# A change to a kernel

A Trainium2 kernel in raw Bass. Each change is traced through the code before it is run; then its result is given, and at the end why.

## The inputs

From the reference program:

~~~python
D_MODEL = 2048
BATCH = 1
SEQ = 256
DEPTH = 1
CHUNK = 64
Q_BLOCK = 128
SB_HEADS = 8
SB_HEAD_DIM = 128
D_SB = SB_HEADS * SB_HEAD_DIM
D_CONV = D_MODEL // 2
CONV_WIDTH = 31
D_FF = 4 * D_MODEL
EPS = 1e-6
IN_SPLITS = (D_SB, D_SB, D_SB, D_CONV, D_CONV, D_MODEL, D_MODEL)
D_IN = sum(IN_SPLITS)
MEM_LEN = 256
RMS_EPS = 1e-6
DN_HEAD_DIM = 128
DN_WIDTH = D_MODEL // 2
DN_HEADS = DN_WIDTH // DN_HEAD_DIM
DN_CONV = 4
DN_CHUNK = 64
RW_HEAD_DIM = 64
RW_WIDTH = D_MODEL - DN_WIDTH
RW_HEADS = RW_WIDTH // RW_HEAD_DIM
RW_DECAY_LORA = 64
RW_AAA_LORA = 64
RW_GATE_LORA = 128
RW_GN_EPS = 64e-5
DN_COLS = 4 * DN_WIDTH + 2 * DN_HEADS
RW_COLS = 3 * RW_WIDTH + RW_DECAY_LORA + RW_AAA_LORA + RW_GATE_LORA
IN_COLS = DN_COLS + RW_COLS
XA_HEADS = 4
XA_HEAD_DIM = 128
XA_WIDTH = XA_HEADS * XA_HEAD_DIM
FFN_HIDDEN = 4 * D_MODEL
_drawn_inputs = setup_inputs
def setup_inputs(seed=0):
    out = dict(first_inputs(seed))
    for name, value in second_inputs(seed + 1).items():
        if name != "x":
            out[name + "_2"] = value
    return out
def setup_inputs(seed=0):
    import zlib
    import numpy as np
    out = dict(_drawn_inputs(seed))
    spreads = {}
    factors = {'g_conv_ln': 3.865,
     'b_conv_ln': 4.654,
     'g_post_mix': 3.362,
     'g_pre_mlp': 3.772,
     'g_post_mlp': 4.06,
     'mix_norm_w_2': 4.854,
     'dn_norm_w_2': 64.0,
     'rw_w2_2': 64.0,
     'rw_a0_2': 5.393,
     'rw_a2_2': 5.964,
     'rw_k_k_2': 64.0,
     'rw_k_a_2': 8.0,
     'rw_ln_w_2': 175.908,
     'rw_ln_b_2': 200.0,
     'xa_norm_w_2': 42.911,
     'mem_norm_w_2': 43.053,
     'ffn_norm_w_2': 35.328,
     'final_norm_w_2': 21.082}
    for name, (base, spread) in spreads.items():
        noise = np.random.default_rng([zlib.crc32(name.encode()), seed]).standard_normal(out[name].shape)
        drawn = base * np.exp(spread * noise) if base else spread * noise
        out[name] = jnp.asarray(drawn.astype(out[name].dtype))
    for name, factor in factors.items():
        out[name] = (out[name] * factor).astype(out[name].dtype)
    return out
~~~

## The kernel

This version passes the check below. Parts that the changes do not touch are left out, as marked.

~~~python
from contextlib import ExitStack
import numpy as np
import concourse.bass as bass
from concourse import mybir
F32 = mybir.dt.float32
F32R = mybir.dt.float32r
ALU = mybir.AluOpType
ACT = mybir.ActivationFunctionType
AX = mybir.AxisListType
P = 128
T = 256
D = 2048
# ... lines 13 to 28 left out
    at, out = 0, {}
# ... lines 30 to 40 left out
HALF = P // 2
# ... lines 42 to 47 left out
    before = (i[:, None] < i[None, :]).astype(np.float32)
# ... lines 49 to 88 left out
    def at(self, name, r=0):
# ... lines 90 to 94 left out
    def wait(self, eng, name, r=0):
        eng.wait_ge(self.sem, self.at(name, r))
# ... lines 97 to 100 left out
def build_program(nc, a, out):
    plan = Plan()
    ctx = ExitStack()
    with ctx:
        base = 16640
        top = [base]
        def at(name, shape, dt, offset=None):
# ... lines 108 to 167 left out
        evacuated = sem("evacuated")
# ... lines 169 to 200 left out
        def run_blocks(eng, n, unroll, body, after=None, each=None):
# ... lines 202 to 272 left out
        def gemm_act(act, g, after=None, follows=None, each=None, left=0, after_first=False):
# ... lines 274 to 350 left out
        def gemm_dve(dve, g, after=None, follows=None, each=None, left=0):
# ... lines 352 to 375 left out
        def gemm_pe(pe, g, after=None, x_tiles=None, of=None, each=None, begun=0):
# ... lines 377 to 468 left out
        def mem_act(act, k):
            if not k:
                act.wait_ge(mem_in, 16)
                blocks_out(act, g_cvo)
# ... lines 473 to 526 left out
        def token_std_act(act, g, n):
            act.wait_ge(acc_first, BY_TOKEN.index(n) + 1)
            token_squares(g.blocks - 1, (0,))
            blocks_out(act, g)
# ... lines 531 to 604 left out
        def gained_rest_act(act, g, n, m, gain, follows):
            split_hi_one(act, follows, 2)
            blocks_out(act, g)
# ... lines 608 to 667 left out
        def y_rest_act(act, g, e, n, weight):
            if not e:
                act_link(nc.scalar.activation(small[:, 140:141], const("ones")[:, 0:1], ACT.Ln))
            blocks_out(act, g)
# ... lines 672 to 747 left out
        both = lambda name: const(name)[:, None, :].to_broadcast([P, 2, P])
        def att_pe(pe, m):
# ... lines 750 to 760 left out
            if m % 2 == 0:
# ... lines 762 to 765 left out
                else:
                    blocks_out(pe, g_qkv)
# ... lines 768 to 814 left out
                nc.vector.tensor_tensor(diag(la), diag(la), both("before"), ALU.mult).then_inc(att_sp, 1)
# ... lines 816 to 892 left out
        def blocks_out(eng, g):
            eng.wait_ge(evacuated, g.b0 + g.blocks + 2)
# ... lines 895 to 898 left out
        DQ, DK, DV, DZ, RR, RK, RV, RL, RG, GA, GB = 0, 8, 16, 24, 32, 40, 48, 56, 57, 58, 59
# ... lines 900 to 905 left out
        g_rv = Gemm(plan, "rw v", w2in, D, 4112 + 2048, 1024, xa, "normed", (work, RV, PAD), norm=4)
# ... lines 907 to 954 left out
        rw_xt = over("rw_xt", [P, 8, P], "xa", 12288)
        rw_mat = {n: over("rw_" + n, [P, 8, P], "xa", 16384 + 4096 * i) for i, n in enumerate(("ba", "ka", "br", "kr"))}
# ... lines 957 to 961 left out
        inv_dve = ["m0a", "m0b", "m1a", "u0a", "m1b", "u0b"]
# ... lines 963 to 966 left out
        LOW, HIGH = slice(0, HALF), slice(HALF, P)
        half4 = lambda n: ps[n][:, 0:T].rearrange("p (b c) -> p b c", b=4)
        pair4 = lambda n: p4[:, 2 * n:2 * n + 2, T:2 * T].rearrange("p x (b c) -> p x b c", b=4)
        swapped = ((LOW, HIGH), (HIGH, LOW))
        def inverse_pe(pe, S, r, upper, nm, xx, tt):
            last = LEVELS - 1
            for l in range(LEVELS):
                for s_, (n, four) in FOUR.items():
# ... lines 975 to 978 left out
                    for m in range(4):
                        if l == last:
                            ins = nc.tensor.matmul(half4(2 * n)[LOW, m], lhsT=upper[:, 4 * n + m], rhs=xx[LOW, n, 0, m],
# ... lines 982 to 994 left out
                for s_, (n, four) in FOUR.items():
                    S.act.wait(pe, f"t{l}{s_}", r)
                    for m in range(4):
                        if l == last:
                            ins = nc.tensor.matmul(half4(2 * n + 1)[LOW, m], lhsT=tt[LOW, 4 * n + m], rhs=xx[LOW, n, 1, m],
# ... lines 1000 to 1009 left out
        def inverse_act(act, S, r, xx, tt, xt):
            yield
            for l in range(1, LEVELS):
                h = slice(0, P) if l + 1 < LEVELS else LOW
# ... lines 1014 to 1027 left out
        def inverse_m0_dve(S, r, n_, nm):
            for s_, (n, four) in FOUR.items():
                S.first.done(nc.vector.tensor_tensor(nm[0][:, four], n_[:, four, LOW], mask(0), ALU.mult), f"m0{s_}", r)
# ... lines 1031 to 1036 left out
        def inverse_dve(dve, S, r, n_, nm, xx, xt):
            last = LEVELS - 1
            for l in range(LEVELS):
                for s_, (n, four) in FOUR.items():
                    S.pe.wait(dve, f"t{l}{s_}", r)
                    if l + 1 < last and not S.pool:
                        S.dve.done(nc.vector.tensor_tensor(nm[0][:, four], n_[:, four, LOW], mask(l + 1), ALU.mult),
# ... lines 1044 to 1049 left out
                for s_, (n, four) in FOUR.items():
# ... lines 1051 to 1054 left out
                    else:
                        ins = nc.vector.tensor_scalar(xt[LOW, four, HIGH], half4(2 * n + 1)[LOW], -1.0, None, ALU.mult)
# ... lines 1057 to 1158 left out
        def gates_act(act):
            blocks_out(act, g_gab)
# ... lines 1161 to 1177 left out
        def gates_dve(dve):
            blocks_out(dve, g_gab)
# ... lines 1180 to 1226 left out
        def dn_pe(pe, r):
# ... lines 1228 to 1265 left out
            yield from inverse_pe(pe, DN, r, dn_n[LOW, :, HIGH], [dn_nm], dn_xx, dn_tt)
# ... lines 1267 to 1328 left out
        def dn_dve(dve, r):
            H = 4 * r
            if not r:
                dve_link(nc.vector.memset(dn_xt[HIGH, :, LOW], 0.0))
# ... lines 1333 to 1341 left out
            nc.vector.tensor_tensor(dn_n[LOW], dn_n[LOW], quad(2)[LOW], ALU.mult)
            DN.dve.done(nc.vector.tensor_tensor(dn_n[HIGH, :, LOW], dn_n[HIGH, :, HIGH], quad(2)[HIGH, :, HIGH], ALU.mult),
# ... lines 1344 to 1425 left out
        lora_in, zeroed = sem("lora_in"), sem("zeroed")
# ... lines 1427 to 1539 left out
        def rwp_dve(dve):
# ... lines 1541 to 1590 left out
            inverse_m0_dve(RW, 0, rw_mat["ba"], rw_nm)
            inverse_x0_dve(dve, RW, 0, rw_nm, rw_xx)
            yield
        MATS = [("ba", rw_a, rw_kk), ("ka", work[:, RK:RK + 8, PAD:COLS], rw_kk), ("br", rw_a, work[:, RR:RR + 8, PAD:COLS]),
                ("kr", work[:, RK:RK + 8, PAD:COLS], work[:, RR:RR + 8, PAD:COLS])]
        RW = Trio("rw", inv_pe, [x for x in inv_dve if x[0] == "u"], inv_act,
                  [f"m{l}{s_}" for l in range(1, LEVELS - 1) for s_ in "ab"] + ["br"])
        RW.first = Steps(sem("rw_first"), ["m0a", "m0b"])
        rw_up = [x[LOW].rearrange("p a (b c) -> p (a b) c", c=HALF) for x in (sq, half)]
        RM = Trio("rw_mats", ["ba", "ka", "br", "kr"], ["ka", "kr"], ["ba", "up", "br"])
# ... lines 1601 to 1623 left out
        halves = (LOW, HIGH)
        def tail_values_pe(pe, r):
            ka, kr = rw_mat["ka"], rw_mat["kr"]
            RM.dve.wait(pe, "kr", r)
            if r < 3:
                RM.act.wait(pe, "up", r + 1)
            else:
                RM.act.wait(pe, "br", r)
            for p in range(2):
                for c in range(2):
                    for hh in (2 * p, 2 * p + 1):
                        nc.tensor.matmul(y_of(hh, c), lhsT=vtok(r, hh, c), rhs=kr[:, unit(hh, c)],
                                         start=(hh < 2 and not c), stop=False)
            for hh in range(4):
                for h in halves:
                    nc.tensor.matmul(r_of[1](hh)[h], lhsT=ka[:, unit(hh, 1), h], rhs=vtok(r, hh, 1), start=(hh < 2), stop=False)
            for hh in range(4):
                for h in halves:
                    ins = nc.tensor.matmul(r_of[0](hh)[h], lhsT=ka[:, unit(hh, 0), h], rhs=vtok(r, hh, 0), start=True,
                                           stop=True)
            RT.pe.done(ins, "r0", r)
        def tail_pe(pe, r):
            br = rw_mat["br"]
            RW.act.wait(pe, "xt", r)
            RW.dve.wait(pe, f"u{LEVELS - 1}b", r)
            RT.act.wait(pe, "r0", r)
            for hh in range(4):
                for h in halves:
                    ins = nc.tensor.matmul(sa_bank[h, hh * 64:(hh + 1) * 64], lhsT=rw_xt[:, unit(hh, 0), h],
# ... lines 1653 to 1671 left out
            for hh in range(4):
                for h in halves:
                    ins = nc.tensor.matmul(sa_bank[h, hh * 64:(hh + 1) * 64], lhsT=rw_xt[:, unit(hh, 1), h],
                                           rhs=rw_rh[:, head(hh)], start=True, stop=True)
            RT.pe.done(ins, "sa1", r)
            RW.pool.wait(pe, "br", r)
# ... lines 1678 to 1681 left out
            for hh in range(4):
                nc.tensor.matmul(y_of(hh, 0), lhsT=rw_sa[0][:, hh], rhs=br[:, unit(hh, 0)], start=False, stop=False)
            yield
            RT.act.wait(pe, "sa1", r)
            for hh in range(4):
                ins = nc.tensor.matmul(y_of(hh, 1), lhsT=rw_sa[1][:, hh], rhs=br[:, unit(hh, 1)], start=False, stop=(hh >= 2))
            RT.pe.done(ins, "y", r)
            yield
        def beside_pe(pe, r):
# ... lines 1691 to 1712 left out
            RM.dve.wait(pe, "ka", r)
            mat(pe, 3, r)
            yield
            if r < 3:
                RM.act.wait(pe, "br", r)
                mat(pe, 0, r + 1)
            yield
        def rw_pe(pe, r):
            if not r:
                RP.dve.wait(pe, "rho")
            else:
                RW.dve.wait(pe, f"u{LEVELS - 1}b", r - 1)
            RM.act.wait(pe, "up", r)
            beside = beside_pe(pe, r)
            for i, _ in enumerate(inverse_pe(pe, RW, r, rw_up[r % 2], rw_nm, rw_xx, rw_tt)):
# ... lines 1728 to 1732 left out
        def two_parts(copy, name, q):
            m = rw_mat[name]
            copy(m[0:64, :, :], q[0:64], slice(0, 64), slice(0, P))
            return copy(m[64:P, :, 64:P], q[64:P, :, 64:P], slice(64, P), slice(64, P))
        def ba_act(act, r, upper):
            ba, q = rw_mat["ba"], pgq(1) if r else quad(2)
            if not upper:
                RM.pe.wait(act, "ba", r)
                if r:
                    RW.pool.wait(act, f"m{LEVELS - 2}b", r - 1)
                    RW.first.wait(act, "m0b", r - 1)
                RM.act.done(nc.scalar.activation(ba[:, :, LOW], q[:, :, LOW], ACT.Copy), "ba", r)
            else:
                if r >= 2:
                    RW.pe.wait(act, f"t{LEVELS - 1}b", r - 2)
                RM.act.done(nc.scalar.activation(rw_up[r % 2], q[LOW, :, HIGH], ACT.Copy), "up", r)
        def tail_act(act, r):
            by_head = lambda c: (pg[:, 0, :, 0:P].rearrange("p a (b c) -> p a b c", b=2) if c else
                                 pg[:, 1, 1, 0:T].rearrange("p (a b c) -> p a b c", a=2, b=2))
            def rh(c):
                RT.pe.wait(act, f"r{c}", r)
                RT.act.done(nc.scalar.activation(rw_rh[:, :, :].rearrange("p (a b) c -> p a b c", a=2), by_head(c),
                                                 ACT.Copy, scale=-1.0), f"r{c}", r)
            def sa(c):
                RT.pe.wait(act, f"sa{c}", r)
                RT.act.done(nc.scalar.activation(rw_sa[c][:, :, :], sa_bank.rearrange("p (b c) -> p b c", b=4),
                                                 ACT.Copy), f"sa{c}", r)
            rh(0)
            yield
            sa(0)
            yield
            RT.pe.wait(act, "st", r)
            for j in range(2):
                ins = nc.scalar.activation(rw_st[:, j], st_bank[:, 64 * j:64 * j + 64], ACT.Copy,
                                           scale=fac[:, 2 * r + j:2 * r + j + 1])
            RT.act.done(ins, "st", r)
            yield
            rh(1)
            yield
            sa(1)
            yield
            RT.pe.wait(act, "y", r)
            RT.act.done(nc.scalar.activation(work[:, RR + 2 * r:RR + 2 * r + 2, PAD:COLS],
                                             y_bank.rearrange("p (j t) -> p j t", j=2), ACT.Copy), "y", r)
            yield
        TAIL_AT = (0, 1, 2, 3, 5)
        def rw_act(act, r, tails):
            for i, _ in enumerate(inverse_act(act, RW, r, rw_xx, rw_tt, rw_xt)):
                if r and i in TAIL_AT:
                    next(tails[r - 1])
                if not r and i in (2, 4):
                    name = "vt01" if i == 2 else "vt23"
                    RP.pe.wait(act, name)
                    RP.act.done(nc.scalar.activation(vt_of(i - 2, 2), pgq(0), ACT.Copy), name)
                if i == 7:
                    RM.pe.wait(act, "br", r)
                    RM.act.done(two_parts(lambda o, x, *_: nc.scalar.activation(o, x, ACT.Copy), "br", pgq(1)), "br", r)
                if i == 9 and r < 3:
                    ba_act(act, r + 1, False)
                    ba_act(act, r + 1, True)
                if i == 10:
                    next(tails[r])
            if r == 3:
                rest_of(tails[r])
        def rw_dve(dve, r):
            masked = lambda name: (lambda o, i, p_, c_: nc.vector.tensor_tensor(
                o, i, const(name)[p_, None, c_].to_broadcast([64, 8, c_.stop - c_.start]), ALU.mult))
            if r:
                RW.act.wait(dve, "xt", r - 1)
                inverse_x0_dve(dve, RW, r, rw_nm, rw_xx)
            for i, _ in enumerate(inverse_dve(dve, RW, r, rw_mat["ba"], rw_nm, rw_xx, rw_xt)):
                if not i and not r:
                    shift_dve(dve, g_rv, RV, v_shifted, 3)
                if i == 4 and not r:
                    RP.dve.done(nc.vector.tensor_tensor(rw_bn[:, 6:8], rw_bn[:, 6:8], rw_v[:, 6:8], ALU.mult), "bn3")
                if i == 6:
                    RM.pe.wait(dve, "ka", r)
                    RM.dve.done(two_parts(masked("before"), "ka", pgq(0)), "ka", r)
                if i == 8:
                    RM.pe.wait(dve, "kr", r)
                    RM.dve.done(two_parts(masked("incl"), "kr", pgq(0)), "kr", r)
                if i == 10 and r < 3:
                    RM.act.wait(dve, "ba", r + 1)
                    RW.pe.wait(dve, f"t{LEVELS - 3}b", r)
                    inverse_m0_dve(RW, r + 1, rw_mat["ba"], rw_nm)
            if r == 3:
                for j in range(8):
# ... lines 1820 to 1833 stand in the diff
                    elif r:
                        RW.pe.wait(pool, f"t{LEVELS - 2}{s_}", r - 1)
                    if l == 2:
                        RW.dve.wait(pool, f"u0{s_}", r)
                    RW.pool.done(nc.gpsimd.tensor_tensor(rw_nm[l % 2][:, four], rw_mat["ba"][:, four, LOW], mask(l),
                                                         ALU.mult), f"m{l}{s_}", r)
            RM.act.wait(pool, "br", r)
            br = rw_mat["br"]
            RW.pool.done(nc.gpsimd.tensor_tensor(br[:, :, :], br[:, :, :], const("incl")[:, None, :].to_broadcast([P, 8, P]),
                                                 ALU.mult), "br", r)
        RN = Trio("rwn", ["mean", "var", "gate"], ["mid", "y1", "y3", "y4", "lo"], ["sq", "ln", "root", "hi"])
        def rwn_pe(pe):
            RT.act.wait(pe, "y", 3)
            RN.pe.done(eight("ones_head", rw_r), "mean")
            yield from skip(2)
            RN.act.wait(pe, "sq")
            RN.pe.done(eight("ones_head", rw_v), "var")
            yield from skip(2)
            RN.act.wait(pe, "ln")
            pe.wait_ge(lora_in, 16 * 5)
            for j in range(8):
                ins = nc.tensor.matmul(all4[:, j], lhsT=rw_g2[:, j * P:(j + 1) * P], rhs=work[:, RG, PAD:COLS], start=True,
                                       stop=True)
            RN.pe.done(ins, "gate")
            yield
        def rwn_act(act):
            yield
            RN.dve.wait(act, "mid")
            RN.act.done(nc.scalar.activation(rw_v, rw_r, ACT.Square), "sq")
            yield from skip(2)
            RN.pe.wait(act, "var")
            RN.act.done(nc.scalar.activation(rw_a[:, :, :], all4, ACT.Ln, scale=1.0 / RW_D, bias=64e-5), "ln")
            RN.act.wait(act, "ln")
            RN.act.done(nc.scalar.activation(rw_a[:, :, :], rw_a[:, :, :], ACT.Exp, scale=-0.5), "root")
            yield from skip(6)
            RN.dve.wait(act, "y4")
            RN.act.done(nc.scalar.activation(xb[:, 8:16, 0:T], rw_r, ACT.Copy), "hi")
        def rwn_dve(dve):
            yield
            RN.pe.wait(dve, "mean")
            RN.dve.done(nc.vector.scalar_tensor_tensor(out=rw_r, in0=all4, scalar=-1.0 / RW_D, in1=rw_r, op0=ALU.mult,
                                                       op1=ALU.add), "mid")
            yield from skip(4)
            RN.act.wait(dve, "root")
            for j in range(8):
                y = work[:, RR + j, PAD:COLS]
                ins = nc.vector.scalar_tensor_tensor(out=y, in0=y, scalar=v2("rw_ln_w_2", j), in1=rw_a[:, j],
                                                     op0=ALU.mult, op1=ALU.mult)
            RN.dve.done(ins, "y1")
            yield
            RN.dve.wait(dve, "y1")
            RN.dve.done(nc.vector.tensor_tensor(rw_r, rw_r, rw_bn[:, :, :], ALU.add), "y3")
            yield
            RN.dve.wait(dve, "y3")
            RN.pe.wait(dve, "gate")
            RN.dve.done(nc.vector.tensor_tensor(rw_r, rw_r, all4, ALU.mult), "y4")
            yield from skip(3)
            RN.act.wait(dve, "hi")
            RN.dve.done(nc.vector.tensor_tensor(xb[:, 8:16, T:2 * T], rw_r, xb[:, 8:16, 0:T].bitcast(F32), ALU.subtract),
                        "lo")
        XA_ = Trio("xat", ["s0", "v", "p0", "s1", "o0", "p1", "o1"],
                   ["nmax0", "div0", "p0", "nmax1", "lo0", "div1", "p1", "lo1"],
                   ["exp0", "v", "exp1", "hi0", "hi1"])
        four = lambda q: slice(4 * q, 4 * q + 4)
        heads = lambda q: (2 * q, 2 * q + 1)
        xo_psum = lambda q: pg[:, 1, q].rearrange("p (h t) -> p h t", h=2)
        def scores_pe(pe, q):
            pe.wait_ge(evacuated, g_xq.b0 + q + 1 + 2)
            for h in heads(q):
                for m in range(2):
                    ins = nc.tensor.matmul(all4[:, 2 * h + m], lhsT=chunk(8 + h, m), rhs=work[:, h, PAD:COLS], start=True,
                                           stop=True)
            XA_.pe.done(ins, f"s{q}")
        def values_pe(pe):
            for n in range(8):
                ins = nc.tensor.transpose(p4[:, 2 + n // 4, (n % 4) * P:(n % 4 + 1) * P], chunk(4 + n // 2, n % 2),
                                          const("ident"))
            XA_.pe.done(ins, "v")
        def turn_pe(pe, q):
            XA_.dve.wait(pe, f"div{q}")
# ... lines 1914 to 2035 left out
        def _(pool):
# ... lines 2037 to 2049 left out
            blocks_out(pool, g_mv)
# ... lines 2051 to 2065 left out
        def _(act):
# ... lines 2067 to 2086 left out
            blocks_out(act, g_glu)
# ... lines 2088 to 2096 left out
            blocks_out(act, g_gcv)
# ... lines 2098 to 2158 left out
            gemm_act(act, g_rr, follows=g_rv, each=step_of(core))
            gemm_act(act, g_rv, follows=g_oa, each=step_of(core))
# ... lines 2161 to 2188 left out
        def _(dve):
# ... lines 2190 to 2214 left out
            blocks_out(dve, g_glu)
# ... lines 2216 to 2300 left out
            gemm_dve(dve, g_rr, lambda m: shift_dve(dve, g_rr, RR, r_shifted, m), follows=g_rv, each=step_of(core))
            gemm_dve(dve, g_rv, lambda m: shift_dve(dve, g_rv, RV, v_shifted, m) if m < 3 else None, follows=g_oa, each=step_of(core))
# ... lines 2303 to 2338 left out
        def _(pe):
# ... lines 2340 to 2389 left out
            gemm_pe(pe, g_rv, each=step_of(core))
# ... lines 2391 to 2438 left out
~~~

## The check

Each version is built for the chip and then run in the instruction-level simulator with its race detector on. The run must end, and the outputs must be finite and agree with the reference within bounds. A version can fail by a data race, a semaphore race, a deadlock, NaN or inf, wrong values, a read of memory that it has not written, or a refusal by the build. The simulator fills memory that was never written with NaN and refuses most reads of bytes that still belong to an earlier tile.

## Change 1, to the kernel above

~~~diff
--- before.py
+++ after.py
@@ -1820,14 +1820,14 @@
                     ins = nc.vector.tensor_scalar(rw_bn[:, j], rw_bn[:, j], v2("rw_ln_b_2", j), None, ALU.add)
                 dve_link(ins)
         def rw_pool(pool, r):
-            if not r:
-                blocks_out(pool, g_rv)
-                for m in ("ka", "br", "kr"):
-                    nc.gpsimd.memset(rw_mat[m][HIGH, :, LOW], 0.0)
-                nc.gpsimd.memset(rw_xt[HIGH, :, LOW], 0.0).then_inc(zeroed, 1)
-                pool.wait_ge(zeroed, 1)
             RM.act.wait(pool, "ba", r)
             for l in range(1, LEVELS - 1):
+                if l == 2 and not r:
+                    blocks_out(pool, g_rv)
+                    for m in ("ka", "br", "kr"):
+                        nc.gpsimd.memset(rw_mat[m][HIGH, :, LOW], 0.0)
+                    nc.gpsimd.memset(rw_xt[HIGH, :, LOW], 0.0).then_inc(zeroed, 1)
+                    pool.wait_ge(zeroed, 1)
                 for s_, (n, four) in FOUR.items():
                     if l > 1:
                         RW.pe.wait(pool, f"t{l - 2}{s_}", r)
~~~

### Trace

1. The diff has one hunk, in `rw_pool`. It moves the round-0 block from the head of the function into the loop, under `if l == 2 and not r`. The block holds `blocks_out(pool, g_rv)` (a wait on `evacuated`), the memsets of `rw_mat["ka"/"br"/"kr"][HIGH, :, LOW]` and `rw_xt[HIGH, :, LOW]`, the increment of `zeroed` and the wait on it. All four buffers lie over "xa". No new operands, shapes or space.

2. Is the block still executed? The loop is `range(1, LEVELS - 1)`. LEVELS is defined in lines left out. The printed `if l == 2:` and the use of `i == 10` on a generator with two stages per level imply at least six levels. So l = 2 is reached once at r = 0, and `zeroed` still gets exactly one increment. Trips r = 1..3 issue the same instructions as before.

3. New Pool order for r = 0:
- wait on "ba".
- l = 1: m1a and m1b write `rw_nm[1]`.
- l = 2: `blocks_out`, four memsets, wait on `zeroed`.
- waits on t0a and u0a, then m2a; likewise m2b.
- l = 3 onward, the wait on "br", then the br mask.

So m1a and m1b no longer imply zeroing or `blocks_out(g_rv)`, while m2a onward still do.

4. Do m1a and m1b need `blocks_out(pool, g_rv)`? They read `rw_mat["ba"]`, which lies over "xa", the input of `g_rv`. That read follows `RM.act.wait(pool, "ba", r)`, so ACT has already written ba into the "xa" region and g_rv must have finished reading the bytes of ba there. DVE also writes `rw_nm[0]` in `inverse_m0_dve(RW, 0, ...)` at about the same stage. The placement of `rw_nm` is left out. The same ACT wait covers the write to `rw_nm[1]` as far as ACT's own order after g_rv reaches.

5. Readers of the zeros in ka and kr: `tail_values_pe` reads `kr[:, unit]` and `ka[:, unit, h]` after `RM.dve.wait(pe, "kr", r)`. It sits at or after DVE step i = 8, which is level 4. DVE's level 2 waits on PE's t2, and t2 consumes `rw_nm[0]` from m2, which follows `pool.wait_ge(zeroed, 1)`. The PE wait on the Pool step is in lines 975 to 978, left out. The passing code needs it for the m2 data. The chain memsets → zeroed → m2a → PE t2a → DVE "kr" → PE stays whole.

6. Is one increment enough for four memsets? The Trainium skill page GPSIMD Engine Reference says completion needs all eight cores, and the TensorE page gives GPSIMD as strict FIFO per core. All four memsets cover partitions 64 to 127 on the same cores, so completion of the last follows the first three.

7. Writers next to the zeros: `two_parts` writes `m[0:64, :, :]` and `m[64:P, :, 64:P]`, disjoint from `[HIGH, :, LOW]`. They occur at DVE i = 6 and 8 and ACT i = 7, all after level 2 in any case. Pool's full br mask comes later on Pool, after the `zeroed` wait.

8. `rw_xt` is the riskier case: does anything touch `[HIGH, :, LOW]` before level 2? The printed DVE write `xt[LOW, four, HIGH]` is in the last-level branch. `tail_pe` reads `rw_xt[:, unit, h]` after `RW.act.wait(pe, "xt", r)` and the wait on the last u step, both downstream of m2. `inverse_x0_dve` takes only `rw_nm` and `rw_xx`. ACT's xt write is left out, but "xt" is awaited together with the last level. A level-0 access to this quarter appears nowhere in the printed lines.

9. Earlier users of these bytes: the memsets now run later than before, still directly after `blocks_out(pool, g_rv)`. Every earlier reader of "xa" that was ordered before them remains so. `rw_up` lies in `sq` and `half`, not here.

10. Deadlock? The block now waits behind "ba" and m1. A cycle would need ba or m1 to depend on `zeroed`. The only printed wait on `zeroed` is Pool's own, and `ba_act` at r = 0 waits only on PE's "ba". PE's mat for "ka", "kr" and "br" writes PSUM, not `rw_mat`. `evacuated` for g_rv does not depend on Pool in any printed line. Other waits on `zeroed` may stand in omitted lines. An early one in ACT before ba would hang, but ACT needs no zeros at that point.

11. Semaphore counts: the `RW.pool.done` order m1a, m1b, m2a, … br is unchanged, and the memsets increment only `zeroed`.

12. No fault follows from the printed lines. The riskiest moved access is the zeroing of `rw_xt[HIGH, :, LOW]` and the ka/kr quarters against PE's tail reads. It is closed by `pool.wait_ge(zeroed, 1)` standing before m2a, on which all later levels depend. The residual risk is a race through omitted lines. The version should pass.

Verdict before the run: it passes the check (chance of passing: 82 in 100).

### Result

The version failed with a data race.

~~~text
RaceCondition: Serialization hazard (Pool instruction with Q7 core 4 writing SBUF partitions 64-79 then Pool instruction with Q7 core 0 writing SBUF partitions 64-79): the earlier instruction is Pool instruction #66 and engine Pool is only synchronized with Pool instructions through #59 when the current instruction issues; two Q7 cores both reading, or both writing, the same 16 SBUF partitions at the same time can corrupt data and hang the Pool engine (seen on trn2 hardware). Make the Pool engine wait for the earlier instruction's completion before it issues the current one.
Earlier instruction:
I-3146 :  PL TensorTensor out=[dt.float32@rw_nm1_98_set+256:[[512, 128], [1, 256]]] in=[dt.float32@rw_ba_105_set+512:[[1024, 128], [128, 4], [1, 64]], dt.float32@masks_67_set+64:[[448, 128], [0, 4], [1, 64]]] op=AluOpType.mult  update:S[rw_pool]++1
Current instruction:
I-3148 :  PL Memset wait:S[evacuated]>=144 out=[dt.float32@rw_ka_106_set+65536:[[1024, 64], [128, 8], [1, 64]]] mode=Const constant=0 
~~~

## Trying a fix

The earlier instruction writes `rw_nm1` from element 256 over 128 partitions: `m1b` of round 0, whose cores count from partition 0, so core 4 writes partitions 64-79. The current one, waiting on `evacuated` >= 144, is the memset of `rw_ka`. Its slice `[HIGH, :, LOW]` starts at partition 64, so core 0 writes those same partitions. Pool is synchronized only through #59, and `m1b` is #66. Moving the block under `if l == 2 and not r` put the memsets behind l = 1 with no wait on Pool's own step; `blocks_out` does not supply one. The repair must make Pool wait for `m1b` before the first memset. That increment follows `m1a` too. The other direction, memsets before `m2a`, already has `pool.wait_ge(zeroed, 1)`, and the four memsets share one start partition.

~~~diff
--- before.py
+++ after.py
@@ -1824,4 +1824,5 @@
             for l in range(1, LEVELS - 1):
                 if l == 2 and not r:
+                    RW.pool.wait(pool, "m1b", r)
                     blocks_out(pool, g_rv)
                     for m in ("ka", "br", "kr"):
~~~

`m1b` is a step of `RW.pool`, already issued when Pool reaches the wait, so the count can be met and no cycle is added; later increments of `rw_pool` come after the wait. All cores have then finished `m1a` and `m1b` before core 0 writes partitions 64-79. No space or count changes. What remains is a hidden race: an omitted early access to `rw_xt` or `rw_mat`, or a reader of the zeros before `m2a`. The printed readers come later, so that risk is small. Chance of passing: 88 in 100.

The patched version passed the check.

The run confirms that a wait on `m1b`'s own step ends the reported hazard and that no further one shows, so the forecast's worry about early accesses did not come true in the simulator; the patched version was not run on a chip. The patch cures the fault. It gives up the overlap of the first memset with the end of `m1b`, and keeps the block behind l = 1.

## Why change 1 failed

The deciding rule comes from the message: two Q7 cores must not both write, or both read, the same 16 partitions at once. It holds although the two instructions write different tensors. The Trainium skill page GPSIMD Engine Reference agrees that consecutive Pool instructions are no barrier. The message reports corruption and hangs on trn2.

Before the change the memsets preceded m1a, and `pool.wait_ge(zeroed, 1)` separated them from it.

The trace in hindsight. Step 3 set down "l = 1: m1a and m1b write `rw_nm[1]`" followed by "`blocks_out`, four memsets", but no step examined the pair m1b and first memset. Step 6 compared the memsets only with each other ("on the same cores"). Step 9 looked only at "Earlier users of these bytes", which leaves out a Pool neighbour on another buffer.

The printed code showed the mismatch: `rw_nm[l % 2][:, four]` spans all partitions, `[HIGH, :, LOW]` starts at 64, and the only wait between them is on `evacuated`.

Step 12's "No fault follows from the printed lines" is false, and it named the wrong riskiest access. The level count in steps 2, 3 and 5 was inferred from printed lines, since the definition of LEVELS is left out, and does not affect the result. The trace named no second fault, and the run of the patched version showed none.

To carry over. When a Pool instruction is moved, compare the start partitions of its operands with those of every Pool instruction before or after it that no wait separates from it, even where the buffers differ. If both write, or both read, and different cores would then serve the same 16 partitions, look for a wait by Pool that implies the earlier instruction has completed, such as one on its own step or on a later step that follows its completion.
